# A change to a kernel

A Trainium2 kernel in Tile. Each change is traced through the code before it is run; then its result is given, and at the end why.

## The inputs

From the reference program:

~~~python
D_MODEL = 1024
BATCH = 1
SEQ = 2048
DEPTH = 1
HEAD_DIM = 64
D_MIX = D_MODEL
D_CONV = D_MIX // 2
D_ATTN = D_MIX - D_CONV
N_HEADS = D_ATTN // HEAD_DIM
CONV_WIDTH = 3
DILATED_BRANCHES = ((128, 1), (512, 4), (2048, 16))
BLOCK = 128
D_FF = ((-(-8 * D_MODEL // 3) + 255) // 256) * 256
D_IN = 3 * D_CONV + 3 * D_ATTN
EPS = 1e-6
kernel_name = "hybrid_shortconv_dilated_swa_swiglu"
_drawn_inputs = setup_inputs
def setup_inputs(seed: int = 0) -> dict:
    key = jax.random.key(seed)
    ks = jax.random.split(key, 13)
    f32 = jnp.float32
    def gain(k_, n):
        return 1.0 + 0.05 * jax.random.normal(k_, (DEPTH, n), f32)
    return {
        "x": jax.random.normal(ks[0], (BATCH, SEQ, D_MODEL), f32),
        "g_mix": gain(ks[1], D_MODEL),
        "w_in": jax.random.normal(ks[2], (DEPTH, D_MODEL, D_IN), f32) * D_MODEL ** -0.5,
        "conv_w": jax.random.normal(ks[3], (DEPTH, CONV_WIDTH, D_CONV), f32) * CONV_WIDTH ** -0.5,
        "g_q": gain(ks[4], HEAD_DIM),
        "g_k": gain(ks[5], HEAD_DIM),
        "g_conv_out": gain(ks[6], D_CONV),
        "g_attn_out": gain(ks[7], D_ATTN),
        "w_out": jax.random.normal(ks[8], (DEPTH, D_MIX, D_MODEL), f32) * D_MIX ** -0.5,
        "g_ffn": gain(ks[9], D_MODEL),
        "w_gate": jax.random.normal(ks[10], (DEPTH, D_MODEL, D_FF), f32) * D_MODEL ** -0.5,
        "w_up": jax.random.normal(ks[11], (DEPTH, D_MODEL, D_FF), f32) * D_MODEL ** -0.5,
        "w_down": jax.random.normal(ks[12], (DEPTH, D_FF, D_MODEL), f32) * D_FF ** -0.5,
    }
def setup_inputs(seed=0):
    import zlib
    import numpy as np
    out = dict(_drawn_inputs(seed))
    spreads = {}
    factors = {}
    for name, (base, spread) in spreads.items():
        noise = np.random.default_rng([zlib.crc32(name.encode()), seed]).standard_normal(out[name].shape)
        drawn = base * np.exp(spread * noise) if base else spread * noise
        out[name] = __import__('jax').numpy.asarray(drawn.astype(out[name].dtype))
    for name, factor in factors.items():
        out[name] = (out[name] * factor).astype(out[name].dtype)
    return out
~~~

## The kernel

This version passes the check below. Parts that the changes do not touch are left out, as marked.

~~~python
from contextlib import ExitStack, nullcontext
import concourse.bass as bass
import concourse.tile as tile
from concourse import bass_isa, mybir
from concourse.masks import make_identity
F32 = mybir.dt.float32
F16 = mybir.dt.float16
I32 = mybir.dt.int32
AF = mybir.ActivationFunctionType
ALU = mybir.AluOpType
AX = mybir.AxisListType
PSUM = bass.MemoryType.PSUM
DRAM = bass.MemoryType.DRAM
P = 128
S = 2048
D = 1024
KC = D // P
NT = S // P
FF = 2816
NF = FF // P
H = 8
HD = 64
EPS = 1e-6
class Builder:
    def __init__(self, tc, A, dbg=None, stage=99):
        self.tc, self.nc, self.A, self.dbg, self.stage = tc, tc.nc, A, dbg or {}, stage
# ... lines 27 to 35 left out
        for _ in range(3):
# ... lines 37 to 73 left out
    def weights(self, cols, ux, dst=None, raw=None):
        nc = self.nc
        C = sum(ap.shape[1] for ap in cols)
# ... lines 77 to 87 left out
        nc.vector.tensor_tensor(un, u, ux, op=ALU.mult)
        if dst:
            wh, wl = dst
        else:
            wh = self.wsp.tile([P, KC, C], F16, name="wh")
            wl = self.wsp.tile([P, KC, C], F16, name="wl")
        nc.scalar.activation(wh, raw, AF.Copy, scale=s)
        nc.vector.scalar_tensor_tensor(wl, raw, s, wh, op0=ALU.mult, op1=ALU.subtract)
        return wh, wl, un
    def spill(self, cols, ux, dst, un):
        wh, wl, u = self.weights(cols, ux)
        self.nc.sync.dma_start(dst[:, 0], wh)
        self.nc.sync.dma_start(dst[:, 1], wl)
        self.nc.gpsimd.tensor_copy(un, u)
    def mm3(self, *args):
        for _ in self.mm3_steps(*args):
            pass
    def mm3_steps(self, ps, lh, ll, rh, rl, ks=range(KC)):
        mm = self.nc.tensor.matmul
        for k in ks:
            self.pe = mm(ps, lhsT=lh(k), rhs=rh(k), start=k == ks[0], stop=False)
            mm(ps, lhsT=lh(k), rhs=rl(k), start=False, stop=False)
            mm(ps, lhsT=ll(k), rhs=rh(k), start=False, stop=k == ks[-1])
            yield
    def split_transposed(self, pspool, src, n, dh, dl):
        nc = self.nc
        for k0 in range(0, n, 4):
            ks = slice(k0, k0 + 4)
            pt = pspool.tile([P, 4, P], F32, name="trp")
# ... lines 117 to 120 left out
    def run(self):
        tc, nc, A = self.tc, self.nc, self.A
        with ExitStack() as ctx:
            cp = ctx.enter_context(tc.tile_pool(name="const", bufs=1))
            self.cp = cp
            dr = ctx.enter_context(tc.tile_pool(name="dram", bufs=1, space=DRAM))
            self.d_ya = dr.tile([P, 4, S], F32, name="d_ya")
            self.d_v = [dr.tile([2, S, P], F16, name=f"d_v{g}") for g in range(4)]
            self.d_u = [[dr.tile([S, HD + 2], F32, name=f"d_u{h}_{b}") for b in range(2)] for h in range(H)]
# ... lines 130 to 136 stand in the diff
            self.d_a = dr.tile([P, NF, S], F32, name="d_a")
            self.ident = cp.tile([P, P], F16, name="ident")
            self.ident32 = cp.tile([P, P], F32, name="ident32")
            self.ones = cp.tile([P, 1], F32, name="ones")
            self.wsm = ctx.enter_context(tc.tile_pool(name="wsm", bufs=3))
            self.big = ctx.enter_context(tc.tile_pool(name="big", bufs=1))
            self.wq = ctx.enter_context(tc.tile_pool(name="wq", bufs=2))
            with ExitStack() as c1:
                e = c1.enter_context
                self.psmm = e(tc.tile_pool(name="psmm", bufs=2, space=PSUM))
                self.qk = e(tc.tile_pool(name="qk", bufs=4))
# ... lines 148 to 160 left out
    def setup(self):
        nc, A, cp = self.nc, self.A, self.cp
# ... lines 163 to 167 left out
        self.uq = cp.tile([P, 5], F32, name="uq")
        self.uo = cp.tile([P, 4], F32, name="uo")
# ... lines 170 to 172 left out
    def norm(self, i, xp, psp, xt):
        nc = self.nc
        n = len(xt)
        ss = self.wsm.tile([P, n], F32, name=f"nx_ss{n}")
# ... lines 177 to 185 left out
        for j in range(n):
# ... lines 187 to 190 left out
            c, t = (i + j) // 4, slice((i + j) % 4 * P, ((i + j) % 4 + 1) * P)
            self.split_transposed(psp, xt[j], KC, self.x[c][0][:, :, t], self.x[c][1][:, :, t])
    def conv_steps(self, j, W, before=None):
        nc, wc = self.nc, self.wc
        NC = 512
        prev = None
        for c in range(S // NC):
            if before:
                before(c)
# ... lines 200 to 215 stand in the diff
            else:
                nc.scalar.copy(cu[:, 0:2], prev[:, NC:NC + 2])
            prev = cu
            nc.vector.scalar_tensor_tensor(cu[:, 2:2 + NC], ups, u, gcs, op0=ALU.mult, op1=ALU.mult)
# ... lines 220 to 227 stand in the diff
            nc.sync.dma_start(self.d_ya[:, j, t], y)
            nc.vector.tensor_reduce(self.yamax[:, j * 4 + c:j * 4 + c + 1], y, axis=AX.X, op=ALU.max,
                                    apply_absolute_value=True)
            nc.scalar.activation(s2, y, AF.Square)
            if j == 1:
# ... lines 233 to 244 stand in the diff
                d = self.ssa[:, 4 * c:4 * c + 4]
                if j == 0:
                    nc.vector.tensor_copy(d, ps)
                else:
                    nc.vector.tensor_tensor(d, ps, d, op=ALU.add)
    def conv_end(self):
        nc, cp = self.nc, self.cp
        m = cp.tile([P, 1], F32, name="cv_m")
        nc.vector.tensor_reduce(m, self.yamax, axis=AX.X, op=ALU.max)
        s, u = self.pow2(cp, self.allmax(cp, m, "ya"), "ya", 13 - 9, 13 - 9)
        self.ga = cp.tile([P, 4], F32, name="ga")
        nc.vector.tensor_scalar_mul(self.ga, self.g_out[0][:, 0:4], s)
        v = cp.tile([P, NT], F32, name="cv_v")
        nc.vector.tensor_scalar(v, self.ssa, 1.0 / 512, EPS, op0=ALU.mult, op1=ALU.add)
        r = self.rsqrt(cp, v, NT, "cvr")
        self.ra = cp.tile([P, NT], F32, name="ra")
        nc.vector.tensor_scalar_mul(self.ra, r, u)
    def mixer(self, ctx):
        tc = self.tc
        self.x = [[self.big.tile([P, KC, 512], F16, name=f"b{2 * c + h}") for h in range(2)] for c in range(4)]
# ... lines 265 to 272 stand in the diff
        with ExitStack() as c:
            e = c.enter_context
            self.wraw = e(tc.tile_pool(name="wraw", bufs=1))
            self.wsp = e(tc.tile_pool(name="wsp", bufs=1))
            xp = self.xp = e(tc.tile_pool(name="nx", bufs=4))
            self.sq = []
            rp = e(tc.tile_pool(name="nxr", bufs=1))
            psp = e(tc.tile_pool(name="nxp", bufs=4, space=PSUM))
            self.cvx = e(tc.tile_pool(name="cvx", bufs=1, space=PSUM))
            self.g_row = rp.tile([P, D], F32, name="g_row")
            nc.scalar.dma_start(self.g_row, A["g_mix"][0].partition_broadcast(P))
# ... lines 284 to 291 stand in the diff
            raw0 = self.wraw.tile([P, 3, KC, P], F32, name="wraw")
            W = [None] * 3
            def first(m):
                cs = slice(m * P, (m + 1) * P)
                W[m] = self.weights([cols(0)[m]], ux, dst=(t0[:, 0, :, cs], t0[:, 1, :, cs]), raw=raw0[:, m])
            def norm(i, n):
                tags = ("nx_x", "nx_x", "nx_x", "nx_x", "kb", "kb", "qT", "qT") + 8 * ("nx_x",)
                self.norm(i, xp, psp, [(self.qk if tg != "nx_x" else xp).tile([P, D], F32, name=tg) for tg in tags[i:i + n]])
            spills = []
# ... lines 301 to 310 stand in the diff
                        first(2)
                        first(0)
                        first(1)
# ... lines 314 to 330 stand in the diff
        nc.sync.dma_start(wt, self.d_wq[g])
        wh, wl = wt[:, 0], wt[:, 1]
        u = self.uq[:, g:g + 1]
        st["u"] = u
        yield
        qT = [self.qk.tile([P, S], F16, name="qT") for _ in range(2)]
        ka = [self.qk.tile([P, S], F16, name="ka") for _ in range(2)]
        kb = [self.qk.tile([P, S], F16, name="kb") for _ in range(2)]
        dv = self.d_v[g]
        for i in range(0, NT, 2):
            f = self.at.tile([P, 2, 4, HD], F32, name="qkf", bufs=2)
            vs = self.at.tile([P, 2, 2, 2, HD], F16, name="vs", bufs=2)
            for j in range(2):
                t = slice((i + j) % 4 * P, ((i + j) % 4 + 1) * P)
                xh, xl = self.x[i // 4]
                ps = self.psmm.tile([P, 512], F32, name="mm")
# ... lines 347 to 349 left out
                pv = ps[:, 256:384].rearrange("p (h d) -> p h d", h=2)
# ... lines 351 to 358 left out
            ss = self.at.tile([P, 8], F32, name="qk_ss")
# ... lines 360 to 368 left out
            hl = self.at.tile([P, 2, 2, 5, HD], F16, name="qkhl", bufs=2)
# ... lines 370 to 375 left out
            for n_, dst in enumerate((qT, ka, kb)):
                pt = self.pstr.tile([P, 2, 2, P], F16, name="tr")
                for h in range(2):
                    for j in range(2):
                        o = (0, 128, 192)[n_]
                        nc.tensor.transpose(pt[:, h, j], hf[:, j, h, o:o + P], self.ident)
                for h in range(2):
                    nc.scalar.copy(dst[h][:, i * P:(i + 2) * P], pt[:, h].rearrange("p j t -> p (j t)"))
            yield
        st.update(qT=qT, ka=ka, kb=kb)
    def attn_steps(self, g, st):
# ... lines 387 to 407 stand in the diff
                    nc.vector.tensor_tensor(w[:, q], bm, X[q][:, :, HD + 1], op=ALU.subtract)
                nc.scalar.activation(w, w, AF.Exp)
                X = [x[:, :, 0:HD + 1] for x in X]
                e = nc.vector if last else nc.gpsimd
                for q in range(3):
                    e.tensor_tensor(X[q], X[q], w[:, q].unsqueeze(2).broadcast_to([P, n, HD + 1]), op=ALU.mult)
                e.tensor_tensor(X[1], X[1], X[2], op=ALU.add)
                e.tensor_tensor(X[0], X[0], X[1], op=ALU.add)
                nc.vector.reciprocal(bm, X[0][:, :, HD])
                nc.vector.tensor_scalar_mul(bm, bm, uv)
# ... lines 418 to 515 stand in the diff
            self.attention_pairs()
    def attention_pairs(self):
        nc, A = self.nc, self.A
        mask = self.at.tile([P, 256], F32, name="mask")
        nc.gpsimd.memset(mask, 0.0)
        nc.gpsimd.affine_select(mask[:, 0:P], mask[:, 0:P], pattern=[[1, P]], compare_op=ALU.is_ge,
                                fill=-1e30, base=0, channel_multiplier=-1)
        nc.gpsimd.affine_select(mask[:, P:256], mask[:, P:256], pattern=[[-1, P]], compare_op=ALU.is_ge,
                                fill=-1e30, base=0, channel_multiplier=1)
        self.mask = mask
# ... lines 526 to 535 left out
        self.kap = self.at.tile([P, 1], F32, name="kap")
        self.nkap = self.at.tile([P, 1], F32, name="nkap")
        nc.vector.tensor_scalar_mul(self.kap, u, HD ** -0.5 * 2.0 ** -22)
        nc.vector.tensor_scalar_mul(self.nkap, self.kap, -1.0)
        self.g_ffn_row = self.rows.tile([P, D], F32, name="g_row2")
        nc.scalar.dma_start(self.g_ffn_row, A["g_ffn"][0].partition_broadcast(P))
        self.g_ffn = self.row_scale(self.g_ffn_row, "gffn", 7)
        nc.vector.tensor_scalar_mul(self.g_ffn_row, self.g_ffn_row, self.g_ffn[1])
        self.g_at_row = self.rows.tile([P, 512], F32, name="g_row3")
# ... lines 545 to 569 stand in the diff
            cs = slice(n * 512, (n + 1) * 512)
            w = [self.wo[2 * half + k // 2] for k in range(4)]
            yield from self.mm3_steps(ps, lambda k: mt[:, 0, k], lambda k: mt[:, 1, k],
                                      lambda k: w[k][:, 0, k % 2, cs], lambda k: w[k][:, 1, k % 2, cs], range(4))
# ... lines 574 to 609 stand in the diff
            e = c.enter_context
            op = e(tc.tile_pool(name="op", bufs=1))
            psp = e(tc.tile_pool(name="opp", bufs=2, space=PSUM))
            g_ffn, g_at = self.g_ffn_row, self.g_at_row
            mb = self.big.tile([P, 2, 2, 4, 2, P], F16, name="b5")
            junk = op.tile([P, 512], F16, name="junk")
            def prep(p):
                mt = mb[:, p % 2]
                yb = op.tile([P, 2, 512], F32, name="yb", bufs=2)
                for j in range(2):
                    tt = slice((p + 8 * j) * P, (p + 8 * j + 1) * P)
                    for g in range(4):
                        nc.sync.dma_start(yb[:, j, g * P:(g + 1) * P], self.d_y[g][tt])
                ss = op.tile([P, 2], F32, name="op_ss", bufs=2)
                for j in range(2):
                    nc.scalar.activation(junk, yb[:, j], AF.Square, accum_out=ss[:, j:j + 1])
                nc.vector.tensor_scalar(ss, ss, 1.0 / 512, EPS, op0=ALU.mult, op1=ALU.add)
                r = self.rsqrt(op, ss, 2, "opr")
                for j in range(2):
                    nc.vector.scalar_tensor_tensor(yb[:, j], yb[:, j], r[:, j:j + 1], g_at, op0=ALU.mult, op1=ALU.mult)
# ... lines 630 to 646 stand in the diff
                        pass
# ... lines 648 to 657 stand in the diff
                            nc.tensor.transpose(pt[:, q], xn[:, (4 * k + q) * P:(4 * k + q + 1) * P], self.ident32)
                        nc.scalar.copy(T[(0, 1, 7, 2)[2 * j + k]], pt)
                g = nc.gpsimd
                g.tensor_tensor(T[4], T[7], T[0], op=ALU.subtract)
                g.tensor_tensor(T[6], T[2], T[7], op=ALU.subtract)
                g.tensor_tensor(T[5], T[2], T[4], op=ALU.subtract)
                g.tensor_tensor(T[3], T[1], T[5], op=ALU.subtract)
                hl = op.tile([P, 7, 2, 4, P], F16, name="hl")
                for q, n in ((0, 2), (1, 2), (2, 2), (3, 1)):
                    o = hl[:, 2 * q:2 * q + n]
                    nc.scalar.copy(o[:, :, 0], t[q][:, 0:n])
# ... lines 669 to 688 stand in the diff
        e.tensor_tensor(s[:, 1], s[:, 0], a11, op=ALU.subtract)
        e.tensor_tensor(s[:, 3], a12, s[:, 1], op=ALU.subtract)
    ORDER = (0, 5, 4, 1, 6, 3, 2)
    BANK = (0, 0, 2, 1, 2, 1, 1)
    NP = NF // 2
    def wmax(self, raw):
        m = self.wsm.tile([P, 1], F32, name="w_m1")
        self.nc.vector.tensor_reduce(m, raw.rearrange("p a b -> p (a b)"), axis=AX.X, op=ALU.max,
                                     apply_absolute_value=True)
# ... lines 698 to 703 left out
    def left(self, w, f):
        nc = self.nc
        raw = self.wq.tile([P, KC, 2 * P], F32, name="wq")
        for h in range(2):
            nc.sync.dma_start(raw[:, :, h * P:(h + 1) * P],
                              w[:, (f + self.NP * h) * P:(f + self.NP * h + 1) * P].rearrange("(c p) n -> p c n", p=P))
        s, u = self.pow2(self.wsm, self.wmax(raw), "w", 12, 12)
        un = self.wsm.tile([P, 1], F32, name="w_un")
        nc.vector.tensor_tensor(un, u, self.g_ffn[0], op=ALU.mult)
        a11, a12, a21, a22 = (raw[:, 4 * k:4 * k + 4, h * P:(h + 1) * P] for h in range(2) for k in range(2))
        t = self.fs.tile([P, 4, 4, P], F32, name="t")
        self.winograd_s(nc.gpsimd, t, a11, a12, a21, a22)
        src = (a11, a12, t[:, 3], a22, t[:, 0], t[:, 1], t[:, 2])
        W = [None] * 7
        for n in self.ORDER:
            W[n] = self.wsplit(src[n], s)
        return W, un
    def down(self, f):
        nc, wd = self.nc, self.A["w_down"][0]
        raw = self.wq.tile([P, KC, 2 * P], F32, name="wq")
# ... lines 724 to 732 left out
        g.tensor_tensor(t[:, 1], b12, b11, op=ALU.subtract)
        g.tensor_tensor(t[:, 3], b22, b12, op=ALU.subtract)
        g.tensor_tensor(t[:, 2], b22, t[:, 1], op=ALU.subtract)
        g.tensor_tensor(t[:, 0], b21, t[:, 2], op=ALU.subtract)
        for n, x in enumerate((b11, b21, b22, t[:, 0], t[:, 1], t[:, 2], t[:, 3])):
            w = self.wsplit(x, s)
            nc.sync.dma_start(self.d_wd[n][:, f], w.rearrange("p a b c -> p a (b c)"))
    TAG = ("b0", "b2", "b6", "b5", "b4", "b1", "b3")
    def ffn_load(self, pool, n, cc, tag):
# ... lines 742 to 750 stand in the diff
        NP = self.NP
        with ExitStack() as c:
            e = c.enter_context
            psg = self.psg
            psu = e(tc.tile_pool(name="psu", bufs=4, space=PSUM))
            fp = e(tc.tile_pool(name="fd", bufs=1))
            amax = fp.tile([P, NP, 8], F32, name="amax")
            self.wpow = fp.tile([P, NP], F32, name="wpow")
            with ExitStack() as c2:
                e2 = c2.enter_context
                gp = e2(tc.tile_pool(name="gp", bufs=2))
                hbp = e2(tc.tile_pool(name="hb", bufs=1))
# ... lines 763 to 781 left out
                Wn = self.Wn
                for f in range(NP):
                    W = Wn
                    for cc in range(2):
                        if cc == 1:
                            if f + 1 < NP:
                                Wn = (self.left(wg, f + 1), self.left(wu, f + 1))
# ... lines 789 to 791 left out
                        pg = [psg.tile([P, 512], F32, name="ps") for _ in range(3)]
                        pu = [psu.tile([P, 512], F32, name="ps") for _ in range(3)]
# ... lines 794 to 829 left out
            with ExitStack() as c2:
                e2 = c2.enter_context
                xp = e2(tc.tile_pool(name="dx", bufs=1))
                ep = e2(tc.tile_pool(name="de", bufs=2))
                sp = fp
                x1 = []
# ... lines 836 to 858 left out
                    raw = self.wq.tile([P, 4, 4, P], F32, name="wq")
# ... lines 860 to 876 left out
                def run(b, p, L, B, u):
                    f0, f1 = sets[b]
                    n_f = f1 - f0
                    ps = [(psg, psu)[p % 2].tile([P, 512], F32, name="ps") for _ in range(3)]
# ... lines 881 to 887 left out
                    def add(ij, bank, s_):
# ... lines 889 to 930 left out
def kernel(**inputs):
# ... lines 932 to 938 left out
    for name in _INS:
        a = _np.ascontiguousarray(inputs[name])
        arrays[f"in_{name}_dram"] = a
        args[name] = nc.dram_tensor(f"in_{name}_dram", a.shape, _mybir.dt.from_np(a.dtype), kind="ExternalInput").ap()
# ... lines 943 to 948 left out
~~~

## The check

Each version is built for the chip and then run in the instruction-level simulator with its race detector on. The run must end, and the outputs must be finite and agree with the reference within bounds. A version can fail by a data race, a semaphore race, a deadlock, NaN or inf, wrong values, a read of memory that it has not written, or a refusal by the build. The simulator fills memory that was never written with NaN and refuses most reads of bytes that still belong to an earlier tile. Tile gives a tile its slot at its first write; tiles of one tag take their slots in the order in which the code first writes them, while other ready work may be reordered; a deadlock over slots is found when the kernel is built.

## Change 1, to the kernel above

~~~diff
--- before.py
+++ after.py
@@ -130,7 +130,6 @@
             self.d_wq = [dr.tile([P, 2, KC, 384], F16, name=f"d_wq{g}") for g in range(5)]
             self.d_wo = [dr.tile([P, 2, KC, 256], F16, name=f"d_wo{g}") for g in range(4)]
             self.d_y = [dr.tile([S, P], F32, name=f"d_y{g}") for g in range(4)]
-            self.d_m = dr.tile([P, 8, 2, 4, 2, P], F16, name="d_m")
             self.d_x1 = dr.tile([S, D], F32, name="d_x1")
             self.d_h = [dr.tile([P, 8, 2, 4, P], F16, name=f"d_h{n}") for n in range(7)]
             self.d_wd = [dr.tile([P, NF // 2, 2, 512], F16, name=f"d_wd{n}") for n in range(7)]
@@ -200,16 +199,16 @@
             t = slice(c * NC, (c + 1) * NC)
             def gemm(m):
                 wh, wl, u = W[m]
-                ps = (self.cvx.tile([P, NC], F32, name="cvx") if m == 0 else self.psmm.tile([P, NC], F32, name="mm"))
+                ps = self.cvx.tile([P, NC], F32, name="cvx") if m == 0 and j < 3 else self.psmm.tile([P, NC], F32, name="mm")
                 xh, xl = self.x[c]
-                self.mm3(ps, lambda k: wh[:, k], lambda k: wl[:, k], lambda k: xh[:, k], lambda k: xl[:, k])
+                yield from self.mm3_steps(ps, lambda k: wh[:, k], lambda k: wl[:, k], lambda k: xh[:, k], lambda k: xl[:, k])
                 return ps, u
-            gc, u = gemm(2)
+            gc, u = yield from gemm(2)
             w1 = self.qk.tile([P, 2, NC], F32, name="qT")
             gcs, a = w1[:, 0], w1[:, 1]
             nc.scalar.activation(gcs, gc, AF.Copy, scale=u)
-            yield
-            ups, u = gemm(0)
+            yield True
+            ups, u = yield from gemm(0)
             cu = self.qk.tile([P, D], F32, name="ka")
             if c == 0:
                 nc.gpsimd.memset(cu[:, 0:2], 0.0)
@@ -220,8 +219,8 @@
             nc.scalar.activation(a, cu[:, 2:2 + NC], AF.Copy, scale=wc[:, j, 2:3])
             nc.vector.scalar_tensor_tensor(a, cu[:, 1:1 + NC], wc[:, j, 1:2], a, op0=ALU.mult, op1=ALU.add)
             nc.vector.scalar_tensor_tensor(a, cu[:, 0:NC], wc[:, j, 0:1], a, op0=ALU.mult, op1=ALU.add)
-            yield
-            gb, u = gemm(1)
+            yield True
+            gb, u = yield from gemm(1)
             w2 = self.qk.tile([P, 2, NC], F32, name="kb")
             y, s2 = w2[:, 0], w2[:, 1]
             self.dve = nc.vector.scalar_tensor_tensor(y, gb, u, a, op0=ALU.mult, op1=ALU.mult)
@@ -233,12 +232,12 @@
                 if c % 2 == 0:
                     self.sq.append(self.xp.tile([P, 2, NC], F32, name="nx_x"))
                 nc.gpsimd.tensor_copy(self.sq[c // 2][:, c % 2], s2)
-            elif j > 1:
+            elif j == 2:
                 acc = self.sq[c // 2][:, c % 2]
                 nc.gpsimd.tensor_tensor(acc, acc, s2, op=ALU.add)
                 s2 = acc
-            yield
-            if j in (0, 3):
+            yield True
+            if j != 1:
                 ps = self.pstr.tile([P, 4], F32, name="tr")
                 for i in range(4):
                     nc.tensor.matmul(ps[:, i:i + 1], lhsT=s2[:, i * P:(i + 1) * P], rhs=self.ones, start=True, stop=True)
@@ -265,8 +264,7 @@
         with tc.tile_pool(name="pstr", bufs=1, space=PSUM) as self.pstr:
             self.in_and_conv()
             self.rows = ctx.enter_context(tc.tile_pool(name="rows", bufs=1))
-            with tc.tile_pool(name="at", bufs=1) as self.at:
-                self.attention()
+            self.attention()
     def in_and_conv(self):
         tc, nc, A = self.tc, self.nc, self.A
         w_in, w_out = A["w_in"][0], A["w_out"][0]
@@ -284,8 +282,6 @@
             self.setup()
             self.g_in = self.row_scale(self.g_row, "gin", 9)
             ux = self.g_in[0]
-            def piece(t, m):
-                return t[0][:, 0, :, m * P:(m + 1) * P], t[0][:, 1, :, m * P:(m + 1) * P], t[1]
             def cols(j):
                 return [w_in[:, o + j * P:o + (j + 1) * P] for o in (0, 512, 1024)]
             t0 = self.wq.tile([P, 2, KC, 384], F16, name="wq")
@@ -301,10 +297,11 @@
             for m in range(4):
                 spills.append(lambda m=m: self.spill([w_in[:, o + m * P:o + (m + 1) * P] for o in (1536, 2048, 2560)], ux,
                                                      self.d_wq[m], self.uq[:, m:m + 1]))
+            spills.append(lambda: self.spill(cols(3), ux, self.d_wq[4], self.uq[:, 4:5]))
             for m in range(4):
                 spills.append(lambda m=m: self.spill([w_out[:, 256 * m:256 * (m + 1)]], self.g_out[1], self.d_wo[m],
                                                      self.uo[:, m:m + 1]))
-            for j in range(4):
+            for j in range(3):
                 def before(c):
                     if j == 0 and c == 0:
                         norm(0, 4)
@@ -314,17 +311,22 @@
                         self.g_out = self.gains(self.cp, [A["g_conv_out"][0], A["g_attn_out"][0]], "gout", 9)
                     if j == 0 and c < 3:
                         norm(4 * c + 4, 4)
-                for n, _ in enumerate(self.conv_steps(j, W, before)):
-                    if n == 5 and j < 3:
+                n = -1
+                for step in self.conv_steps(j, W, before):
+                    n += bool(step)
+                    if not step:
+                        continue
+                    if n == 5 and j < 2:
                         t1 = self.wq.tile([P, 2, KC, 384], F16, name="wq")
                         with tc.issue_after(self.dve.ins):
                             u1 = self.weights(cols(j + 1), ux, dst=(t1[:, 0], t1[:, 1]))[2]
-                    elif j > 0 and n in (2, 8, 11) and spills:
+                    elif n in ((8, 11), (2, 8, 11), (2, 5, 8, 10))[j]:
                         spills.pop(0)()
-                if j < 3:
-                    W = [piece((t1, u1), m) for m in range(3)]
+                if j < 2:
+                    W = [self.piece((t1, u1), m) for m in range(3)]
             assert not spills
-            self.conv_end()
+    def piece(self, t, m):
+        return t[0][:, 0, :, m * P:(m + 1) * P], t[0][:, 1, :, m * P:(m + 1) * P], t[1]
     def qkv_steps(self, g, st):
         nc = self.nc
         wt = self.wq.tile([P, 2, KC, 384], F16, name="wq")
@@ -387,21 +389,28 @@
         nc = self.nc
         uv = self.at.tile([P, 1], F32, name="uv")
         nc.vector.tensor_scalar_mul(uv, st["u"], 2.0 ** 20)
-        for h in range(2):
+        V, U, R = {}, {}, {}
+        def load_v(h, b):
+            dv = self.d_v[g][h]
+            t = V[h, b] = self.vp.tile([P, NT, P], F16, name="v", bufs=2)
+            if b == 1:
+                nc.sync.dma_start(t.rearrange("p (n r) c -> p n (r c)", n=4), dv.rearrange("(n p r) c -> p n (r c)", n=4, r=4))
+            elif b == 2:
+                nc.sync.dma_start(t.rearrange("p r c -> p (r c)"), dv.rearrange("(p r) c -> p (r c)", r=16))
+            else:
+                nc.sync.dma_start(t, dv.rearrange("(t p) c -> p t c", p=P))
+        order = [(h, b) for h in range(2) for b in (1, 2, 0)]
+        if g == 3:
+            order = [(0, 1), (0, 2), (1, 1), (1, 2), (0, 0), (1, 0)]
+        for h, b in order:
             qT, ka, kb = st["qT"][h], st["ka"][h], st["kb"][h]
-            dv = self.d_v[g][h]
-            vt = {b: self.vp.tile([P, NT, P], F16, name=f"v{b}") for b in (1, 2, 0)}
-            nc.sync.dma_start(vt[1].rearrange("p (n r) c -> p n (r c)", n=4),
-                              dv.rearrange("(n p r) c -> p n (r c)", n=4, r=4))
-            nc.sync.dma_start(vt[2].rearrange("p r c -> p (r c)"), dv.rearrange("(p r) c -> p (r c)", r=16))
-            nc.sync.dma_start(vt[0], dv.rearrange("(t p) c -> p t c", p=P))
-            U, R = {}, []
+            load_v(h, b)
             last = g == 3 and h == 1
             def combine(c, n):
                 ts = slice(c, c + n)
-                bm = self.at.tile([P, NT], F32, name="bm")[:, 0:n]
-                w = self.at.tile([P, 3, NT], F32, name="cw")[:, :, 0:n]
-                X = [r[:, ts] for r in (U[0], *R)]
+                bm = self.at.tile([P, NT], F32, name="bm", bufs=2)[:, 0:n]
+                w = self.at.tile([P, 3, NT], F32, name="cw", bufs=2)[:, :, 0:n]
+                X = [r[:, ts] for r in (U[h, 0], R[h, 1], R[h, 2])]
                 nc.vector.tensor_tensor(bm, X[0][:, :, HD + 1], X[1][:, :, HD + 1], op=ALU.min)
                 nc.vector.tensor_tensor(bm, bm, X[2][:, :, HD + 1], op=ALU.min)
                 for q in range(3):
@@ -418,98 +427,87 @@
                 y = X[0][:, :, 0:HD]
                 e.tensor_tensor(y, y, bm.unsqueeze(2).broadcast_to([P, n, HD]), op=ALU.mult)
                 (nc.gpsimd if last else nc.sync).dma_start(self.d_y[g].rearrange("(t p) c -> p t c", p=P)[:, ts, h * HD:(h + 1) * HD], y)
-            for b in (1, 2, 0):
-                U[b] = self.up.tile([P, NT, HD + 2], F32, name=f"u{b}")
-                V = vt[b]
-                def cols(tl, u, prev):
-                    if b == 0:
-                        return tl[:, (u - prev) * P:(u + 1) * P]
-                    if b == 1:
-                        n, r = u // 4, u % 4
-                        return tl[:, (n - prev) * 512 + r:(n + 1) * 512:4]
-                    return tl[:, u::16]
-                def has_prev(u):
-                    return 1 if (b == 0 and u > 0) or (b == 1 and u >= 4) else 0
-                for u0 in (0, 8, 4, 12) if last and b == 0 else range(0, NT, 4):
-                    av = self.psav.tile([P, 4, HD], F32, name="av")
-                    for u1 in (u0, u0 + 2):
-                        sp = self.pss.tile([P, 2, 256], F32, name="s")
-                        for i in range(2):
-                            u = u1 + i
-                            pv = has_prev(u)
-                            lo = 0 if pv else P
-                            q = cols(qT, u, 0)
-                            nc.tensor.matmul(sp[:, i, lo:256], lhsT=q, rhs=cols(ka, u, pv), start=True, stop=False)
-                            nc.tensor.matmul(sp[:, i, lo:256], lhsT=q, rhs=cols(kb, u, pv), start=False, stop=True)
-                        sm = self.ep.tile([P, 2, 256], F32, name="sm")
-                        for i in range(2):
-                            lo = 0 if has_prev(u1 + i) else P
-                            nc.vector.tensor_tensor_reduce(sm[:, i, lo:256], sp[:, i, lo:256], self.mask[:, lo:256],
-                                                           accum_out=U[b][:, u1 + i, HD + 1:HD + 2], op0=ALU.add,
-                                                           op1=ALU.min, scale=self.nkap, scalar=3e38)
-                        e = sm
-                        pt = self.pst.tile([P, 2, 2, P], F32, name="pt")
-                        for i in range(2):
-                            u = u1 + i
-                            lo = 0 if has_prev(u) else P
-                            nc.scalar.activation(e[:, i, lo:256], sm[:, i, lo:256], AF.Exp, scale=-1.0,
-                                                 bias=U[b][:, u, HD + 1:HD + 2], accum_out=U[b][:, u, HD:HD + 1])
-                            for x in range(lo // P, 2):
-                                nc.tensor.transpose(pt[:, i, x], e[:, i, x * P:(x + 1) * P], self.ident32)
-                        ph = self.ep.tile([P, 2, 2, P], F16, name="ph")
-                        pl = self.ep.tile([P, 2, 2, P], F16, name="pl")
-                        pvs = [has_prev(u1 + i) for i in range(2)]
-                        if all(pvs):
-                            parts = [(slice(0, 2), slice(0, 2))]
-                        elif not any(pvs):
-                            parts = [(slice(0, 2), slice(1, 2))]
-                        else:
-                            parts = [(slice(i, i + 1), slice(1 - pvs[i], 2)) for i in range(2)]
-                        for a_, b_ in parts:
-                            nc.scalar.copy(ph[:, a_, b_], pt[:, a_, b_])
-                            nc.vector.tensor_tensor(pl[:, a_, b_], pt[:, a_, b_], ph[:, a_, b_], op=ALU.subtract)
-                        for i in range(2):
-                            u = u1 + i
-                            ks = [(1, u)] if not pvs[i] else [(0, u - (1 if b == 0 else 4)), (1, u)]
-                            ops = [(p_, x, V[:, kb_, o:o + HD]) for p_, o in ((ph, 0), (ph, HD), (pl, 0))
-                                   for x, kb_ in ks]
-                            for n_, (p_, x, v_) in enumerate(ops):
-                                self.pe_av = nc.tensor.matmul(av[:, u - u0], lhsT=p_[:, i, x], rhs=v_,
-                                                 start=n_ == 0, stop=n_ == len(ops) - 1)
-                        yield
-                    nc.vector.tensor_copy(U[b][:, u0:u0 + 4, 0:HD], av)
-                    if last and b == 0:
-                        combine(u0, 4)
-                if b > 0:
-                    du = self.d_u[2 * g + h][b - 1]
-                    if b == 1:
-                        nc.sync.dma_start(du.rearrange("(n p r) c -> p n (r c)", n=4, r=4),
-                                          U[b].rearrange("p (n r) c -> p n (r c)", n=4))
+            Ub = U[h, b] = self.up.tile([P, NT, HD + 2], F32, name="u1" if last and b == 0 else f"u{b}")
+            Vb = V[h, b]
+            def cols(tl, u, prev):
+                if b == 0:
+                    return tl[:, (u - prev) * P:(u + 1) * P]
+                if b == 1:
+                    n, r = u // 4, u % 4
+                    return tl[:, (n - prev) * 512 + r:(n + 1) * 512:4]
+                return tl[:, u::16]
+            def has_prev(u):
+                return 1 if (b == 0 and u > 0) or (b == 1 and u >= 4) else 0
+            for u0 in (0, 8, 4, 12) if last and b == 0 else range(0, NT, 4):
+                av = self.psav.tile([P, 4, HD], F32, name="av")
+                for u1 in (u0, u0 + 2):
+                    sp = self.pss.tile([P, 2, 256], F32, name="s")
+                    for i in range(2):
+                        u = u1 + i
+                        pv = has_prev(u)
+                        lo = 0 if pv else P
+                        q = cols(qT, u, 0)
+                        nc.tensor.matmul(sp[:, i, lo:256], lhsT=q, rhs=cols(ka, u, pv), start=True, stop=False)
+                        nc.tensor.matmul(sp[:, i, lo:256], lhsT=q, rhs=cols(kb, u, pv), start=False, stop=True)
+                    sm = self.ep.tile([P, 2, 256], F32, name="sm")
+                    for i in range(2):
+                        lo = 0 if has_prev(u1 + i) else P
+                        nc.vector.tensor_tensor_reduce(sm[:, i, lo:256], sp[:, i, lo:256], self.mask[:, lo:256],
+                                                       accum_out=Ub[:, u1 + i, HD + 1:HD + 2], op0=ALU.add,
+                                                       op1=ALU.min, scale=self.nkap, scalar=3e38)
+                    e = sm
+                    pt = self.pst.tile([P, 2, 2, P], F32, name="pt")
+                    for i in range(2):
+                        u = u1 + i
+                        lo = 0 if has_prev(u) else P
+                        nc.scalar.activation(e[:, i, lo:256], sm[:, i, lo:256], AF.Exp, scale=-1.0,
+                                             bias=Ub[:, u, HD + 1:HD + 2], accum_out=Ub[:, u, HD:HD + 1])
+                        for x in range(lo // P, 2):
+                            nc.tensor.transpose(pt[:, i, x], e[:, i, x * P:(x + 1) * P], self.ident32)
+                    ph = self.ep.tile([P, 2, 2, P], F16, name="ph")
+                    pl = self.ep.tile([P, 2, 2, P], F16, name="pl")
+                    pvs = [has_prev(u1 + i) for i in range(2)]
+                    if all(pvs):
+                        parts = [(slice(0, 2), slice(0, 2))]
+                    elif not any(pvs):
+                        parts = [(slice(0, 2), slice(1, 2))]
                     else:
-                        nc.sync.dma_start(du.rearrange("(p r) c -> p (r c)", r=16), U[b].rearrange("p r c -> p (r c)"))
-                    t = self.up.tile([P, NT, HD + 2], F32, name=f"r{b}")
-                    nc.sync.dma_start(t, du.rearrange("(b p) c -> p b c", p=P))
-                    R.append(t)
-            if not last:
+                        parts = [(slice(i, i + 1), slice(1 - pvs[i], 2)) for i in range(2)]
+                    for a_, b_ in parts:
+                        nc.scalar.copy(ph[:, a_, b_], pt[:, a_, b_])
+                        nc.vector.tensor_tensor(pl[:, a_, b_], pt[:, a_, b_], ph[:, a_, b_], op=ALU.subtract)
+                    for i in range(2):
+                        u = u1 + i
+                        ks = [(1, u)] if not pvs[i] else [(0, u - (1 if b == 0 else 4)), (1, u)]
+                        ops = [(p_, x, Vb[:, kb_, o:o + HD]) for p_, o in ((ph, 0), (ph, HD), (pl, 0))
+                               for x, kb_ in ks]
+                        for n_, (p_, x, v_) in enumerate(ops):
+                            self.pe_av = nc.tensor.matmul(av[:, u - u0], lhsT=p_[:, i, x], rhs=v_,
+                                             start=n_ == 0, stop=n_ == len(ops) - 1)
+                    yield
+                (nc.scalar.copy if g == 3 else nc.vector.tensor_copy)(Ub[:, u0:u0 + 4, 0:HD], av)
+                if last and b == 0:
+                    combine(u0, 4)
+            if b > 0:
+                du = self.d_u[2 * g + h][b - 1]
+                if b == 1:
+                    nc.sync.dma_start(du.rearrange("(n p r) c -> p n (r c)", n=4, r=4),
+                                      Ub.rearrange("p (n r) c -> p n (r c)", n=4))
+                else:
+                    nc.sync.dma_start(du.rearrange("(p r) c -> p (r c)", r=16), Ub.rearrange("p r c -> p (r c)"))
+                t = self.up.tile([P, NT, HD + 2], F32, name=("u2", "r3")[b - 1] if last else f"r{b}")
+                nc.sync.dma_start(t, du.rearrange("(b p) c -> p b c", p=P))
+                R[h, b] = t
+            elif not last:
                 combine(0, NT)
-            yield
-    def split_y(self, n):
-        nc = self.nc
-        ya = self.qk.tile([P, 4, 2, P], F32, name="ka")
-        mt = self.qk.tile([P, 2, 4, 2, P], F16, name="kb")
-        nc.sync.dma_start(ya.rearrange("p c t n -> p c (t n)"), self.d_ya[:, :, 2 * n * P:(2 * n + 2) * P])
-        for k in range(4):
-            nc.scalar.activation(mt[:, 0, k], ya[:, k], AF.Copy, scale=self.ga[:, k:k + 1])
-            nc.vector.scalar_tensor_tensor(mt[:, 1, k], ya[:, k], self.ga[:, k:k + 1], mt[:, 0, k],
-                                           op0=ALU.mult, op1=ALU.subtract)
-        nc.sync.dma_start(self.d_m[:, n], mt)
     def attention(self):
         tc = self.tc
         with ExitStack() as c:
             e = c.enter_context
             self.vp = e(tc.tile_pool(name="vp", bufs=1))
+            self.ep = e(tc.tile_pool(name="ep", bufs=3))
             self.up = e(tc.tile_pool(name="up", bufs=1))
-            self.ep = e(tc.tile_pool(name="ep", bufs=3))
+            self.at = e(tc.tile_pool(name="at", bufs=1))
             self.pss = e(tc.tile_pool(name="pss", bufs=2, space=PSUM))
             self.pst = e(tc.tile_pool(name="pst", bufs=2, space=PSUM))
             self.psav = e(tc.tile_pool(name="psav", bufs=1, space=PSUM))
@@ -545,25 +543,36 @@
         nc.scalar.dma_start(self.g_at_row, A["g_attn_out"][0].partition_broadcast(P))
         nc.vector.tensor_scalar_mul(self.g_at_row, self.g_at_row, self.g_out[2])
         sts = [dict() for _ in range(4)]
-        for n, _ in enumerate(self.qkv_steps(0, sts[0])):
-            if n % 17 == 0 and n < 8 * 17:
-                self.split_y(n // 17)
+        for _ in self.qkv_steps(0, sts[0]):
+            pass
         for g in range(4):
             a = self.attn_steps(g, sts[g])
-            p = self.qkv_steps(g + 1, sts[g + 1]) if g < 3 else self.out_a_steps()
-            n = 0
-            marks, lag = [], (99, 99, 99, 1)[g]
-            if g == 3:
-                next(p)
-            for _ in a:
+            p = self.qkv_steps(g + 1, sts[g + 1]) if g < 3 else self.tail_steps()
+            marks = []
+            for n, _ in enumerate(a):
                 marks.append(self.pe_av.ins)
-                with self.tc.issue_after(marks[-lag]) if len(marks) >= lag else nullcontext():
-                    for _ in range(3 if g < 3 else 1):
+                with self.tc.issue_after(marks[n - (16, 16, 16, 6)[g]]) if n >= (16, 16, 16, 6)[g] else nullcontext():
+                    for _ in range(3 if g < 3 or n % 2 else 2):
                         next(p, None)
-            if g == 3:
-                self.rest = p
-            for _ in p if g < 3 else ():
+            for _ in p:
                 pass
+    def tail_steps(self):
+        nc, cp = self.nc, self.cp
+        wt = self.wq.tile([P, 2, KC, 384], F16, name="wq")
+        nc.sync.dma_start(wt, self.d_wq[4])
+        yield from self.conv_steps(3, [self.piece((wt, self.uq[:, 4:5]), m) for m in range(3)])
+        self.conv_end()
+        self.wo = [self.big.tile([P, 2, 2, D], F16, name=f"b{k}") for k in range(4)]
+        for k in range(4):
+            for m in range(4):
+                nc.sync.dma_start(self.wo[k][:, :, :, 256 * m:256 * (m + 1)], self.d_wo[m][:, :, 2 * k:2 * k + 2])
+        self.rau = cp.tile([P, 4, NT], F32, name="rau")
+        for m in range(4):
+            nc.vector.tensor_scalar_mul(self.rau[:, m], self.ra, self.uo[:, m:m + 1])
+        self.ma = self.big.tile([P, 2, 2, 4, 2, P], F16, name="b4")
+        self.x1 = [None] * 8
+        for p in range(2):
+            yield from self.out_a(p)
     def out_half(self, i, mt, x1, half, evac):
         for n in range(2):
             ps = self.psmm.tile([P, 512], F32, name="mm")
@@ -574,36 +583,32 @@
             for b in range(2):
                 m = 2 * n + b
                 evac(m, ps[:, 256 * b:256 * (b + 1)], x1[:, 256 * m:256 * (m + 1)])
-    def out_a_steps(self):
-        nc, cp = self.nc, self.cp
-        self.wo = [self.big.tile([P, 2, 2, D], F16, name=f"b{k}") for k in range(4)]
+    def out_a(self, p):
+        nc = self.nc
+        mt = self.ma[:, p % 2]
+        ya = self.qk.tile([P, 4, 2, P], F32, name="ka" if p < 2 else "kb")
+        for j in range(2):
+            nc.sync.dma_start(ya[:, :, j], self.d_ya[:, :, (p + 8 * j) * P:(p + 8 * j + 1) * P])
         for k in range(4):
-            for m in range(4):
-                nc.sync.dma_start(self.wo[k][:, :, :, 256 * m:256 * (m + 1)], self.d_wo[m][:, :, 2 * k:2 * k + 2])
-        rau = cp.tile([P, 4, NT], F32, name="rau")
-        for m in range(4):
-            nc.vector.tensor_scalar_mul(rau[:, m], self.ra, self.uo[:, m:m + 1])
-        ma = self.big.tile([P, 2, 2, 4, 2, P], F16, name="b4")
-        yield
-        for i0 in range(0, NT, 2):
-            mt = ma[:, i0 // 2 % 2]
-            nc.sync.dma_start(mt, self.d_m[:, i0 // 2])
-            for j in range(2):
-                i = i0 + j
-                rows = slice(i * P, (i + 1) * P)
-                x1 = self.qk.tile([P, D], F32, name="qT")
-                nc.sync.dma_start(x1, self.A["x"][0][rows])
-                xt = self.qk.tile([P, 512], F32, name="kb")
-                def evac(m, ps, xc):
-                    u = rau[:, m, i:i + 1]
-                    if m < 2:
-                        nc.vector.scalar_tensor_tensor(xc, ps, u, xc, op0=ALU.mult, op1=ALU.add)
-                    else:
-                        t = xt[:, 256 * (m - 2):256 * (m - 1)]
-                        nc.scalar.activation(t, ps, AF.Copy, scale=u)
-                        nc.gpsimd.tensor_tensor(xc, xc, t, op=ALU.add)
-                yield from self.out_half(i, mt[:, :, :, j], x1, 0, evac)
-                nc.sync.dma_start(self.d_x1[rows], x1)
+            nc.scalar.activation(mt[:, 0, k], ya[:, k], AF.Copy, scale=self.ga[:, k:k + 1])
+            nc.vector.scalar_tensor_tensor(mt[:, 1, k], ya[:, k], self.ga[:, k:k + 1], mt[:, 0, k],
+                                           op0=ALU.mult, op1=ALU.subtract)
+        self.x1[p] = []
+        for j in range(2):
+            i = p + 8 * j
+            x1 = self.qk.tile([P, D], F32, name="kb" if p % 3 == 1 else "qT")
+            nc.sync.dma_start(x1, self.A["x"][0][i * P:(i + 1) * P])
+            xt = self.qk.tile([P, 768], F32, name="ka") if p < 2 else None
+            def evac(m, ps, xc):
+                u = self.rau[:, m, i:i + 1]
+                if m < 1 or p >= 2:
+                    nc.vector.scalar_tensor_tensor(xc, ps, u, xc, op0=ALU.mult, op1=ALU.add)
+                else:
+                    t = xt[:, 256 * (m - 1):256 * m]
+                    nc.scalar.activation(t, ps, AF.Copy, scale=u)
+                    nc.gpsimd.tensor_tensor(xc, xc, t, op=ALU.add)
+            yield from self.out_half(i, mt[:, :, :, j], x1, 0, evac)
+            self.x1[p].append(x1)
     def out_b(self):
         tc, nc, A = self.tc, self.nc, self.A
         with ExitStack() as c:
@@ -630,17 +635,13 @@
                     self.split_transposed(psp, yb[:, j], 4, mt[:, 0, :, j], mt[:, 1, :, j])
                 return mt
             def tiles(p, mt):
-                if p % 2:
-                    t = [self.qk.tile([P, 2, 4, P], F32, name="kb") for _ in range(4)]
-                else:
-                    t = [self.big.tile([P, 2, 2, 4, P], F32, name=f"b{6 + q}") for q in range(2)]
-                    t = [t[q // 2][:, q % 2] for q in range(4)]
+                t = [self.big.tile([P, 2, 2, 4, P], F32, name=f"b{6 + q}") for q in range(2)]
+                t = [t[q // 2][:, q % 2] for q in range(4)]
                 T = [t[q // 2][:, q % 2] for q in range(8)]
                 for j in range(2):
                     i = p + 8 * j
                     rows = slice(i * P, (i + 1) * P)
-                    x1 = self.qk.tile([P, D], F32, name="qT")
-                    nc.sync.dma_start(x1, self.d_x1[rows])
+                    x1 = self.x1[p][j]
                     def evac(m, ps, xc):
                         nc.vector.scalar_tensor_tensor(xc, ps, self.uo[:, m:m + 1], xc, op0=ALU.mult, op1=ALU.add)
                     for _ in self.out_half(i, mt[:, :, :, j], x1, 1, evac):
@@ -648,10 +649,10 @@
                     nc.sync.dma_start(self.d_x1[rows], x1)
                     ss = op.tile([P, 1], F32, name="op_s2", bufs=2)
                     xn = self.qk.tile([P, D], F32, name="ka")
-                    nc.scalar.activation(xn, x1, AF.Square, accum_out=ss)
+                    self.act = nc.scalar.activation(xn, x1, AF.Square, accum_out=ss)
                     nc.vector.tensor_scalar(ss, ss, 1.0 / D, EPS, op0=ALU.mult, op1=ALU.add)
                     r = self.rsqrt(op, ss, 1, "n2")
-                    nc.vector.scalar_tensor_tensor(xn, x1, r, g_ffn, op0=ALU.mult, op1=ALU.mult)
+                    self.dve = nc.vector.scalar_tensor_tensor(xn, x1, r, g_ffn, op0=ALU.mult, op1=ALU.mult)
                     for k in range(2):
                         pt = psp.tile([P, 4, P], F32, name="trp")
                         for q in range(4):
@@ -669,20 +670,23 @@
                     (nc.gpsimd if q in (0, 3) else nc.vector).tensor_tensor(o[:, :, 1], t[q][:, 0:n], o[:, :, 0],
                                                                             op=ALU.subtract)
                 for n in range(7):
-                    t = self.hb[0][n][:, p] if p < 4 and n in (0, 5, 4) else self.d_h[n][:, p]
-                    nc.sync.dma_start(t, hl[:, n])
+                    nc.sync.dma_start(self.d_h[n][:, p], hl[:, n])
+            self.Wn = []
             mt = prep(0)
-            self.hb = [[None] * 7, [None] * 7]
-            for _ in self.rest:
-                pass
-            for n in (0, 5, 4):
-                self.hb[0][n] = self.big.tile([P, 4, 2, 4, P], F16, name=self.TAG[n])
             for p in range(8):
                 nx = prep(p + 1) if p < 7 else None
                 tiles(p, mt)
                 mt = nx
+                if 0 < p < 7:
+                    for _ in self.out_a(p + 1):
+                        pass
                 if p == 5:
-                    self.ffn_start()
+                    self.hb = [[None] * 7, [None] * 7]
+                    for n in (0, 5, 4):
+                        self.ffn_load(self.big, n, 0, self.TAG[n])
+                if p in (3, 5):
+                    with tc.issue_after(self.dve.ins), tc.issue_after(self.act.ins):
+                        self.Wn.append(self.left(A[("w_gate", "w_up")[len(self.Wn)]][0], 0))
     def winograd_s(self, e, s, a11, a12, a21, a22):
         e.tensor_tensor(s[:, 0], a21, a22, op=ALU.add)
         e.tensor_tensor(s[:, 2], a11, a21, op=ALU.subtract)
@@ -742,9 +746,6 @@
         t = pool.tile([P, 4, 2, 4, P], F16, name=tag)
         self.nc.sync.dma_start(t, self.d_h[n][:, 4 * cc:4 * cc + 4])
         self.hb[cc][n] = t
-    def ffn_start(self):
-        self.Wn = [self.left(self.A["w_gate"][0], 0)]
-        self.Wn.append(self.left(self.A["w_up"][0], 0))
     def ffn(self):
         tc, nc, A = self.tc, self.nc, self.A
         wg, wu = A["w_gate"][0], A["w_up"][0]
~~~

### Trace

1. Inventory, in diff order.
   - `d_m` goes.
   - `conv_steps`: `gemm` becomes a generator over `mm3_steps`; PSUM tag `cvx` is used only for `j < 3`, otherwise `mm`; the stage yields become `yield True`; the square-sum branches move to `j == 2` and `j != 1`.
   - `mixer`/`attention`: pool `at` opens inside `attention`.
   - `in_and_conv`: one more spill (`d_wq[4]`, `uq[:, 4:5]`), three convolutions instead of four, `conv_end` moved out, `piece` becomes a method.
   - `attn_steps`: V tiles share tag `v` with two slots; a new order for `g == 3`; U/R tags renamed for `last`; `bm` and `cw` get two slots.
   - `split_y` goes; `tail_steps` and `out_a` come; the issue lags change.
   - `out_b`: reads `self.x1`, calls `out_a(p + 1)`, loads `hb` by `ffn_load`, calls `left` at p = 3 and 5.

2. Spill count. The list holds 4 + 1 + 4 = 9. The marks `((8, 11), (2, 8, 11), (2, 5, 8, 10))` pop 2 + 3 + 4 = 9, so `assert not spills` holds. `n` advances only on `True`, three per c, so it runs 0..11. In j = 2, n == 5 pops a spill because the first branch asks `j < 2`. `self.g_out` is set in `before(0)` of j = 0, ahead of the w_out spills.

3. Convolution 3. `wt` is loaded from `d_wq[4]`, shape `[P, 2, KC, 384]`, which the fifth spill writes with `cols(3)`; `piece` cuts it into three 128-column parts, as for `t1`. Is a closed pool used? `cvx` is excluded by `j < 3`, and `self.xp` only serves `j == 1`. `pstr` is still open, because `attention()` runs inside its `with`. Square sums: j = 0 copies to `d`, j = 2 adds the accumulated j = 1 + 2, j = 3 adds its own. The total is complete before `conv_end`. Where `wc`, `ssa` and `yamax` are allocated is left out.

4. PSUM during attention: `psmm` 2, `pstr` 1, `pss` 2, `pst` 2, `psav` 1, which is 8 banks. The Trainium skill gives 8 per partition, so the sum fits.

5. The `up` pool: `tile_pool(name="up", bufs=1)`, so every tag has one slot. Tags for g < 3, per head: (h,1) writes U as `u1` and R as `r1`; (h,2) writes `u2` and `r2`; (h,0) writes `u0`, then `combine(0, NT)` reads `U[h, 0]`, `R[h, 1]`, `R[h, 2]`. Each tag has one live tile, and the next head waits on the earlier combine. Nothing in the combine waits on the next head, so these groups run through.

6. Tags for g = 3, order `[(0, 1), (0, 2), (1, 1), (1, 2), (0, 0), (1, 0)]`, with `last` true for h = 1:
   - (0,1): U `u1`, R `r1`.
   - (0,2): U `u2`, R `r2`.
   - (1,1): U `u1`; R is `("u2", "r3")[b - 1]` with b = 1, so `u2`.
   - (1,2): U takes `f"u{b}"`, since `"u1"` applies only for b == 0, so `u2`; R is `r3`.
   - (0,0): U `u0`.
   - (1,0): U `u1`.

   The sequence on `u2` is `U[0,2]`, `R[1,1]`, `U[1,2]`.

7. Can `U[1,2]` get the slot after `R[1,1]`? `R[1,1]` is first written by `nc.sync.dma_start(t, du...)` at the end of pass (1,1). Its readers are in `combine`, through `X = [r[:, ts] for r in (U[h, 0], R[h, 1], R[h, 2])]` for h = 1. That is called only in pass (1,0), under `if last and b == 0: combine(u0, 4)`, four times. The slot is released only after all of these accesses.

8. What does that combine need? It reads `R[1,2]` (`X[2]`), for example in `nc.vector.tensor_tensor(bm, bm, X[2][:, :, HD + 1], op=ALU.min)`, and `e.tensor_tensor(X[1], X[1], X[2], op=ALU.add)` writes `R[1,1]` from it. `R[1,2]` is loaded from `d_u[7][1]`, which is written by `nc.sync.dma_start(du..., Ub...)` from `U[1,2]`. `U[1,2]` is first written by `accum_out=Ub[:, u1 + i, HD + 1:HD + 2]` of pass (1,2), which needs the `u2` slot.

9. The chain closes: first write of `U[1,2]` → release of `R[1,1]` → combine of (1,0) → load of `R[1,2]` → store of `U[1,2]` → first write of `U[1,2]`. Could the two first writes swap? Tiles of one tag are first written in code order, and (1,1) stands before (1,2) in `order`. A swap would not have arisen from reordering other ready work either. Is there a second slot? Neither `self.up.tile` call gives `bufs`, so one slot remains. The cycle does not depend on timing.

10. Is the neighbouring reuse sound? `U[1,0]` on `u1` follows `U[1,1]`, whose last reader is its store to `d_u`, so it is free in time. `r3` has one tile. Tag `v` with two slots follows `V` use order pass by pass. Only `u2` loops.

11. qk tags (four slots). g = 3 holds two of `qT`, `ka`, `kb`; convolution 3 rotates in the other two. `out_a(0)` puts two x1 on `qT`, `out_a(1)` two on `kb`; on `ka`, `xt` is freed by its evacuations and `ya` by the instructions that write `mt`. In `out_b`, `tiles(p)` consumes `x1[p]` before `out_a(p + 1)`: p = 1 makes `x1[2]`, p = 3 makes `x1[4]` on `kb`, p = 6 makes `x1[7]` on `kb`. All eight entries are filled, at most four slots held.

12. `ffn_load` at p = 5 writes `b0`, `b1`, `b4` while `out_a(7)` at p = 6 still uses `wo[0]`, `wo[1]` and `ma` there. Is that overwritten early? The releases wait for all accessors, `out_a(7)` included, and `out_a(7)` reads nothing of `hb`. The loads are merely late. They read `d_h[n][:, 0:4]`, now written for all p.

13. Shapes in `out_a`: `ma[:, p % 2]` is `[P, 2, 4, 2, P]`; `ya[:, k]` is `[P, 2, P]`; `xt` is 768 columns for m = 1..3, and None is untouched for p ≥ 2. Rows `p + 8 * j` match those in `tiles`.

14. Weighing: the only fault found is the `u2` cycle in g = 3, certain on every schedule and met while the build places slots, before any value could be computed. The forecast is a deadlock over the `u2` slot of pool `up`.

Verdict before the run: it deadlocks (chance of passing: 3 in 100).

### Result

The version deadlocked.

~~~text
DeadlockException: Deadlock detected!
Tile wq_13742 (needed by I-13743, InstDMACopy from kernel.py::712) is waiting for a slot of tag 'wq' (without tag= or offset=, a tile's tag is its name) of pool 'wq' (bufs=2); all of that tag's slots are held by wq_10014, wq_13153.
Tile v_11495 (needed by I-11496, InstDMACopy from kernel.py::401) is waiting for a slot of tag 'v' (without tag= or offset=, a tile's tag is its name) of pool 'vp' (bufs=2); all of that tag's slots are held by v_10886, v_11148.
Tile s_10953 (needed by I-10954, InstMatmult from kernel.py::450) is waiting for a slot of tag 's' (without tag= or offset=, a tile's tag is its name) of pool 'pss' (bufs=2); all of that tag's slots are held by s_10890, s_10919.
Tile u2_10888 (needed by I-10896, InstCustomDveAnt from kernel.py::455) is waiting for a slot of tag 'u2' (without tag= or offset=, a tile's tag is its name) of pool 'up' (bufs=1); all of that tag's slots are held by u2_10884.
If the tiles on a line above must be live at the same time, raise bufs= for their tag or give some of them another tag.
  line 946, in kernel: with _tile.TileContext(nc, schedule_with_timeline_sim=True) as tc:
~~~

## Trying a fix

Steps 6 to 9 found this fault: u2_10888 is `U[1,2]`, refused the single `u2` slot of pool `up` by u2_10884, `R[1,1]`. A repair must put `R[1,1]` on `r3`; `R[1,2]` can then take `u2`, needed only after `U[1,2]` is stored.

~~~diff
--- before.py
+++ after.py
@@ -496,5 +496,5 @@
                 else:
                     nc.sync.dma_start(du.rearrange("(p r) c -> p (r c)", r=16), Ub.rearrange("p r c -> p (r c)"))
-                t = self.up.tile([P, NT, HD + 2], F32, name=("u2", "r3")[b - 1] if last else f"r{b}")
+                t = self.up.tile([P, NT, HD + 2], F32, name=("r3", "u2")[b - 1] if last else f"r{b}")
                 nc.sync.dma_start(t, du.rearrange("(b p) c -> p b c", p=P))
                 R[h, b] = t
~~~

Tag `u2` now goes `U[0,2]`, `U[1,2]`, `R[1,2]`, and the load of `R[1,2]` already follows the store that frees `U[1,2]`. Tag `u1` keeps three U tiles, and `r3` holds only `R[1,1]`. No tag, size or slot count is added. The waits on `s`, `v` and `wq` look like consequences. A fault hidden in `tail_steps` or `out_b` is the remaining risk; passing is likely. Chance of passing: 88 in 100.

The patched version passed the check.

The run confirms that the swap of `u2` and `r3` removes the deadlock, and that no second fault stops this check; the patched version was not run on a chip. The patch cures the fault and keeps the pass order and the slot counts of change 1. "must put `R[1,1]` on `r3`" is too strong: leaving that tile on `u2` and moving its load behind the store of `U[1,2]` would also break the cycle.

## Why change 1 failed

The rule that decides the case comes from the section on the check: a tile takes its slot at its first write, and tiles of one tag are first written in code order. Tile releases a slot only after all accesses of the tile that holds it. Before the change, U tiles and R tiles never shared a tag, and each head's combine stood in the code before the next head's first writes.

On a chip. The build stops while the instructions are being ordered, so no program exists and nothing reaches a chip.

The trace in hindsight. Steps 6 to 9 decided it, and they hold. The counts hold when recomputed: 2 + 3 + 4 = 9 spills, 2 + 1 + 2 + 2 + 1 = 8 PSUM banks, four combine calls, and `d_u[7][1]` from 2 * 3 + 1. Step 3 left open where `wc`, `ssa` and `yamax` are allocated. The patched version changes only two tile names, so its pass also bears out, for this check, that convolution 3, the `qk` tags and the late `ffn_load` of steps 3, 11 and 12 bring no further failure.

To carry over. When a change puts another tile on a tag or moves a first write, list that tag's first writes in code order, and check that no access of a tile that holds a slot needs what the tile waiting for that slot, or a later tile of the tag, must produce.
